# A change to a kernel

A Trainium2 kernel in raw Bass. Each change is traced through the code before it is run; then its result is given, and at the end why.

## The inputs

From the reference program:

~~~python
D_MODEL = 1024
BATCH = 1
SEQ = 1024
DEPTH = 1
CHUNK = 64
Q_BLOCK = 128
EPS = 1e-6
N_BRANCHES = 4
BRANCH_WIDTH = D_MODEL // 4
HEADS = 4
HEAD_DIM = BRANCH_WIDTH // HEADS
D_FF = 4 * D_MODEL
DN_DK = HEAD_DIM
DN_DV = HEAD_DIM
CONV_K = 4
MLA_NOPE = HEAD_DIM
MLA_ROPE = HEAD_DIM // 2
MLA_V = HEAD_DIM
MLA_Q_LORA = D_MODEL // 4
MLA_KV_LORA = D_MODEL // 8
ROPE_THETA = 10000.0
GLA_DK = HEAD_DIM // 2
GLA_DV = HEAD_DIM
GLA_RANK = 16
GLA_TAU = 16.0
FOX_DH = HEAD_DIM
IN_SIZES = (
    HEADS * (2 * DN_DK + DN_DV), HEADS * DN_DV, HEADS, HEADS,
    MLA_Q_LORA, MLA_KV_LORA, MLA_ROPE,
    HEADS * GLA_DK, HEADS * GLA_DK, HEADS * GLA_DV, HEADS * GLA_DV, GLA_RANK,
    HEADS * FOX_DH, HEADS * FOX_DH, HEADS * FOX_DH, HEADS,
)
IN_WIDTH = sum(IN_SIZES)
CTX_LEN = 256
GRID_W = 64
N_MIXERS = 4
BRANCH_W = D_MODEL // 2
MIX_W = N_MIXERS * BRANCH_W
HEAD_DIM_2 = 64
N_HEADS_A = BRANCH_W // HEAD_DIM_2
A_CONV = 4
RG_C = 8.0
B_CONV = 3
C_CONV = 31
N_IN_SLOTS = 11
def setup_inputs(seed=0):
    out = dict(first_inputs(seed))
    for name, value in second_inputs(seed + 1).items():
        if name != "x":
            out[name + "_2"] = value
    return out
def setup_inputs(seed=0):
    import zlib
    import numpy as np
    out = dict(_drawn_inputs(seed))
    spreads = {}
    factors = {'mla_q_norm': 5.526,
     'mla_kv_norm': 3.896,
     'ctx_2': 46.04,
     'mod_b_2': 3.359,
     'norm_g_2': 4.476,
     'a_br_2': 59.477,
     'a_bi_2': 42.465,
     'c_ln_g_2': 174.918,
     'c_ln_b_2': 200.0,
     'c_pw_b_2': 200.0,
     'd_b_2': 37.552,
     'd_scale_2': 8.0,
     'gla_gate_bias': 5.248,
     'c_ctx_2': 8.0}
    for name, (base, spread) in spreads.items():
        noise = np.random.default_rng([zlib.crc32(name.encode()), seed]).standard_normal(out[name].shape)
        drawn = base * np.exp(spread * noise) if base else spread * noise
        out[name] = jnp.asarray(drawn.astype(out[name].dtype))
    for name, factor in factors.items():
        out[name] = (out[name] * factor).astype(out[name].dtype)
    return out
~~~

## The kernel

This version passes the check below. Parts that the changes do not touch are left out, as marked.

~~~python
from contextlib import ExitStack
import numpy as np
import concourse.bass as bass
from concourse import mybir
F32 = mybir.dt.float32
F32R = mybir.dt.float32r
ALU = mybir.AluOpType
ACT = mybir.ActivationFunctionType
AX_X = mybir.AxisListType.X
P = 128
S = 1024
D = 1024
KT = D // P
HALF = 512
NH = S // HALF
BLK = S // P
HEADS, DH = 4, 64
CH = 64
# ... lines 19 to 23 left out
GRID_W = 64
# ... lines 25 to 28 left out
        self.c, self.engine, self.sem, self.base = c, engine, c.steps[engine], c.base[engine]
        self.at, self.count, self.order, n = {}, {}, [], 0
# ... lines 31 to 43 left out
    def value(self, name, k=None, i=0):
        return i * self.n + (self.base + self.place(name, k))
# ... lines 46 to 48 left out
    def step(self, name):
        assert self.order[self.next] == name, (self.engine, self.order[self.next], name)
        self.next = (self.next + 1) % self.n
        return self.sem
# ... lines 53 to 71 left out
        self.psum = ctx.enter_context(nc.psum_tensor("psum", [P, 8, HALF], F32))
# ... lines 73 to 298 left out
class EarlyGates:
# ... lines 300 to 309 left out
    def begin(self, n, hidden, bank, then=None):
        c = self.c
        self.ready = c.ahead is not None
        assert not self.ready or c.ahead == (self.weights.tensor.name, self.first, KT)
        assert n % 2 == 0
        self.n, self.hidden, self.bank, self.following = n, hidden, bank, then
        c.ahead = then and (then[0].tensor.name, then[1], then[2])
        self.u0, self.l0, self.f0, self.h0 = c.units, list(c.loads), self.first, self.halves
        c.units += n
        c.loads = [x + n // 2 for x in c.loads]
        self.first += n
        self.halves += n
        self.planned = 0
        self.programs = {}
        return self
    def take(self, portions):
        start = self.planned
        self.planned += portions
        assert self.planned <= PORTIONS * self.n
        return start
    def _run(self, name, program, eng, upto):
# ... lines 331 to 334 left out
        while state[1] is not None and state[1] <= upto:
            state[1] = next(state[0], None)
    def pe(self, eng, upto):
        self._run("pe", self.pe_program, eng, upto - 1)
    def act(self, eng, upto):
        self._run("act", self.act_program, eng, upto)
    def dve(self, eng, upto):
        self._run("dve", self.dve_program, eng, upto)
    def sp(self, eng, upto):
        self._run("sp", self.sp_program, eng, upto)
    def pe_program(self, pe):
        c, nc = self.c, self.nc
        for u in range(self.n):
            s = u % 2
            for h in range(NH):
                half = 2 * u + h
                bank = self.bank(half)
                for k in range(KT):
                    yield KT * half + k
                    if k == 0 and h == 0:
                        pe.wait_ge(c.low_ready, self.u0 + u + 1)
                    if k == 0 and self.h0 + half:
                        same = [n for n in range(half) if self.bank(n) == bank]
                        pe.wait_ge(self.copied, 2 * self.h0 + (same[-1] + 1 if same else 0))
                    at = slice(k * P, (k + 1) * P)
                    for n, (wp, xp) in enumerate(((0, 0), (0, 1), (1, 0))):
                        mm = nc.tensor.matmul(c.psum[:, bank, :], c.parts[:, s, wp, at],
                                              self.hidden[:, k, xp, h * HALF:(h + 1) * HALF],
# ... lines 363 to 365 left out
    def act_program(self, act):
# ... lines 367 to 373 left out
        def keep(u, h):
            half = 2 * self.h0 + 2 * u + h
# ... lines 376 to 379 left out
            if half >= 2:
                act.wait_ge(self.stored[h], 16 * (half // 2))
# ... lines 382 to 439 left out
        for name, (program, at) in self.programs.items():
# ... lines 441 to 482 left out
    dma, vecs = Steps(c, "dma", [("load", 48)]), Steps(c, "vec", [("eps", 2)])
# ... lines 484 to 498 left out
def norm_input(nc, c, t, hidden):
    with ExitStack() as ctx:
# ... lines 501 to 505 left out
        half = BLK // NH
        act = Steps(c, "act", [("square", half), "root", ("square_1", half), "root_1",
                               ("high", KT * NH)])
        vecs = Steps(c, "vec", ["rstd", ("scaled", half), "rstd_1", ("scaled_1", half),
                                ("low", KT * NH)])
        pes = Steps(c, "pe", [("turned", KT * NH)])
# ... lines 512 to 516 left out
        with nc.Block() as block:
# ... lines 518 to 525 left out
            def _(a):
                for h in range(NH):
                    for b in range(half):
# ... lines 529 to 534 left out
                        at = half * h + b
# ... lines 536 to 539 left out
                    blocks = slice(half * h, half * h + half)
                    nc.scalar.activation(root[:, blocks], ss[:, blocks], ACT.Sqrt, scale=1.0 / D,
                                         bias=c.eps[:, 0:1]).then_inc(act.step("root" + tag[h]), 1)
                for g in range(KT * NH):
                    h, k = g // KT, g % KT
                    a.wait_ge(pes.sem, pes.value("turned", g))
                    nc.scalar.activation(hidden[:, k, 0, h * HALF:(h + 1) * HALF],
# ... lines 547 to 552 left out
            def _(v):
                for h in range(NH):
                    blocks = slice(half * h, half * h + half)
# ... lines 556 to 559 left out
                    for b in range(half * h, half * h + half):
                        nc.vector.tensor_scalar(x[:, b, :], x[:, b, :], rstd[:, b:b + 1], None,
                                                ALU.mult).then_inc(vecs.step("scaled" + tag[h]), 1)
                for g in range(KT * NH):
# ... lines 564 to 566 left out
                    nc.vector.scalar_tensor_tensor(
                        hidden[:, k, 1, cols], c.psum[:, g % 4, :], vec(c, "norm_mix_pre", k),
                        hidden[:, k, 0, cols].bitcast(F32), ALU.mult, ALU.subtract).then_inc(
# ... lines 570 to 575 left out
            def _(p):
                for g in range(KT * NH):
# ... lines 578 to 582 left out
                    for q in range(half):
                        mm = nc.tensor.transpose(c.psum[:, g % 4, q * P:(q + 1) * P],
                                                 x[:, half * h + q, k * P:(k + 1) * P], c.ident[:])
# ... lines 586 to 588 left out
def project(nc, c, weights, first, n_units, hidden, out, then=None, act_epilogue=None,
# ... lines 590 to 593 left out
    gemm(nc, c, weights, n_units, KT, lambda k, part, h: hidden[:, k, part, h * HALF:(h + 1) * HALF],
# ... lines 595 to 603 left out
        self.row = c.sb("mod_row", [P, D], ctx=ctx)
        self.sums = c.sb("mod_sums", [P, 2, 3 * KT, 2], ctx=ctx)
# ... lines 606 to 610 left out
        self.vecs = Steps(c, "vec", [f"product{m}" for m in range(n)]
                          + ["whole0", "whole1", "mod", "scale", "times", "plus", "gate"])
# ... lines 613 to 652 left out
        c, nc, vecs, mod = self.c, self.nc, self.vecs, self.sums[:, 0, :, :]
# ... lines 654 to 670 left out
def tokens_to_channels(nc, c, o_tok, o, early, portions, gate, gain):
    with ExitStack() as ctx:
# ... lines 673 to 678 left out
        vecs = Steps(c, "vec", ["sums", "rstd", "scaled", ("out", 4)])
        pes = Steps(c, "pe", [("turned", 4)])
        view = o_tok.rearrange("p b (h d) -> p (b h) d", d=DH)
        e = early.take(portions)
        half, whole = e + portions // 2, e + portions
        with nc.Block() as block:
            @block.scalar
            def _(a):
                nc.scalar.activation(sq[:], view, ACT.Square).then_inc(act.step("square"), 1)
                a.wait_ge(vecs.sem, vecs.value("sums"))
                nc.scalar.activation(root[:], ss[:], ACT.Sqrt, scale=1.0 / DH,
                                     bias=c.eps[:, 0:1]).then_inc(act.step("root"), 1)
                early.act(a, half)
# ... lines 692 to 714 left out
            def _(p):
                early.pe(p, half)
# ... lines 717 to 730 left out
    pes = Steps(c, "pe", [("turned", 4)])
    vecs = Steps(c, "vec", [("kept", 4)])
# ... lines 733 to 752 left out
DN_MASKS = 10
def delta_net(nc, c, t, hidden, small, early, merged_ctx):
    with ExitStack() as ctx:
        proj = c.sb("dn_projected", [P, 8, S], ctx=ctx)
        o_tok = c.sb("dn_out_tokens", [P, BLK + 1, 256], ctx=ctx)
        with ExitStack() as inner:
# ... lines 759 to 761 left out
            masks = c.sb("dn_masks", [P, DN_MASKS, CH], ctx=inner)
            select = c.sb("dn_row_selectors", [P, 10, P], ctx=inner)
            project(nc, c, t["w_in"], 2, 8, hidden, proj, early.then())
            early.begin(14, hidden,
                        lambda half: 7 if 8 <= half < 25 else 6 + half % 2, (t["w_in"], 10, KT))
            delta_net_inputs(nc, c, t, proj, rows, g_tok, small, padded_rows, masks, select, early)
            delta_net_chunks(nc, c, t, proj, padded_rows, g_tok, o_tok, masks, select, early)
# ... lines 769 to 773 left out
def delta_net_inputs(nc, c, t, proj, rows, g_tok, small, padded_rows, masks, select, early):
    with ExitStack() as ctx:
# ... lines 776 to 785 left out
        vecs = Steps(c, "vec", ["zero", ("conv", 24), "rstd", "relu", "soft", "g", "gc", "to_end",
                                ("unit", 4), ("g_tok", 2)])
        pes = Steps(c, "pe", ["sums", ("spread", 4), ("turned", 2)])
# ... lines 789 to 794 left out
        g0 = early.take(64)
        with nc.Block() as block:
            @block.sync
            def _(sp):
                for dst, src in ((head_sums[:], t["head_sums"]),
                                 (restart[:], t["restart"].partition_broadcast(P)),
                                 (head_rows[0:8], t["head_rows"]), (select[:], t["selectors"]),
                                 (masks[:], t["dn_masks"])):
# ... lines 803 to 821 left out
                a.wait_ge(pes.sem, pes.value("sums"))
# ... lines 823 to 936 left out
def delta_net_chunks(nc, c, t, proj, rows, g_tok, o_tok, masks, select, early):
    with ExitStack() as ctx:
        def sb(name, *shape):
            return c.sb("dn_" + name, [P, *shape], ctx=ctx)
        ks, qs, kb, kbe, kt, vb = (sb(n, 2, P) for n in
# ... lines 942 to 961 left out
        pes = Steps(c, "pe", [("kk", 4), "tok", ("qk_odd", 2)]
                    + sum([[(f"a_inverse{n}", 2)]
                           + ([carried["pe"][n]] if n < 5 else [("next_rows", 2)])
                           + ([(f"grow{n}", 2)] if n < 5 else []) + [(f"grow_turned{n}", 2)]
                           for n in levels], []) + [("uw", 4)])
# ... lines 967 to 984 left out
        act, vecs = Steps(c, "act", a_spec), Steps(c, "vec", v_spec)
# ... lines 986 to 992 left out
        ps = c.psum
# ... lines 994 to 1029 left out
        def new_state(half):
            q = slice(64 * half, 64 * half + 64)
# ... lines 1032 to 1045 left out
        e = early.take(PORTIONS * BLK)
        with nc.Block() as block:
# ... lines 1048 to 1051 left out
            def _(g):
# ... lines 1053 to 1056 left out
                def body(i, par):
                    for n in levels:
# ... lines 1059 to 1061 left out
                        nc.gpsimd.tensor_tensor(
                            heads(a_lev[:, n - 1, :]), a_t[:], over_heads(masks[:, 3 + n, :]),
# ... lines 1064 to 1102 left out
            def _(v):
# ... lines 1104 to 1110 left out
                def spread_first(i):
# ... lines 1112 to 1119 left out
                    tt(dec_t[:], dec[:], over_heads(masks[:, 0, :]), ALU.add).then_inc(
                        vecs.step(f"upper.{i}"), 1)
                def spread_rest(i):
                    cols, par = slice(i * P, (i + 1) * P), i % 2
                    tt(dec[:], dec[:], over_heads(masks[:, 1, :]), ALU.add).then_inc(
                        vecs.step(f"lower.{i}"), 1)
                    tt(vb[:], proj[:, 4:6, cols], beta, ALU.mult).then_inc(
# ... lines 1127 to 1138 left out
                def body(i, par):
# ... lines 1140 to 1147 left out
                    tt(a_0[:], a_0[:], over_heads(masks[:, 2, :]), ALU.mult).then_inc(
                        vecs.step(f"a_level0.{i}"), 1)
                    v.wait_ge(vecs.sem, made("a_level0", i))
                    tt(inv[:], over_heads(masks[:, DN_MASKS - 1, :]), a_0[:], ALU.subtract).then_inc(
                        vecs.step(f"inverse0.{i}"), 1)
                    tt(inv_t[:], a_t[:], over_heads(masks[:, 3, :]),
                       ALU.mult).then_inc(vecs.step(f"a_level0t.{i}"), 1)
                    v.wait_ge(vecs.sem, made("a_level0t", i))
                    tt(inv_t[:], over_heads(masks[:, DN_MASKS - 1, :]), inv_t[:],
# ... lines 1157 to 1197 left out
            def _(p):
                mm = nc.tensor.matmul
                spread_rows(slice(0, P), lambda: first_rows)
                def body(i, par):
# ... lines 1202 to 1224 left out
                    for n, src in enumerate((kbe, kt, vb)):
# ... lines 1226 to 1252 left out
                            else:
                                p.wait_ge(act.sem, acted("values_tok", i))
                            read(j, before).then_inc(pes.step(f"read{j}"), 1)
                        elif n < LEVELS - 1:
                            p.wait_ge(vecs.sem, made(f"v_new{j}", i))
                            add(j, before).then_inc(pes.step(f"add{j}"), 1)
                        else:
                            p.wait_ge(act.sem, acted("out", i))
                            spread_rows(slice((i + 1) * P, (i + 2) * P),
                                        lambda: pes.step("next_rows"))
                        early.pe(p, g + 5 + 2 * n)
                        p.wait_ge(act.sem, acted(f"a_inverse{n}", i))
                        p.wait_ge(vecs.sem, made("qk_even" if n == 1 else f"turned{n - 1}", i))
                        if n < LEVELS - 1:
                            for h in range(HEADS):
                                for r in chunks:
                                    last = mm(ps[r, 4, one_head(h)], inv_t[r, h, :],
                                              prod[r, h, :], start=True, stop=True)
                                    if h == HEADS - 1:
                                        last.then_inc(pes.step(f"grow{n}"), 1)
                        for h in range(HEADS):
                            for r in chunks:
                                last = mm(ps[r, 5, one_head(h)], prod[r, h, :], inv_t[r, h, :],
                                          start=True, stop=True)
                                if h == HEADS - 1:
                                    last.then_inc(pes.step(f"grow_turned{n}"), 1)
                        early.pe(p, g + 6 + 2 * n)
                    p.wait_ge(vecs.sem, made(f"turned{LEVELS - 1}", i))
                    p.wait_ge(act.sem, acted("values_tok", i))
                    for h in range(HEADS):
                        for r in chunks:
                            mm(ps[r, 3, one_head(h)], inv_t[r, place(h), :],
                               vb_tok[r, one_head(h)], start=True, stop=True)
                    for h in range(HEADS):
                        for j, r in enumerate(chunks):
                            last = mm(ps[hp(h), 4 + j, one_head(h // 2)], tok[r, one_head(h)],
                                      inv_t[r, place(h), :], start=True, stop=True)
                            if h >= 2:
                                last.then_inc(pes.step("uw"), 1)
                blocks(p, body)
        for s in (pes, pool):
            s.end(BLK)
        act.end()
        vecs.end()
        pes = Steps(c, "pe", ["read0", "add0", "read1", "add1"])
        vecs = Steps(c, "vec", ["v_new0", "fade0", "state_a0", "state_b0", "v_new1"])
        act = Steps(c, "act", ["out"])
        par = (BLK - 1) % 2
        e = early.take(6)
        with nc.Block() as block:
            @block.tensor
            def _(p):
                read(0, par).then_inc(pes.step("read0"), 1)
                early.pe(p, e + 2)
                p.wait_ge(vecs.sem, vecs.value("v_new0"))
                add(0, par).then_inc(pes.step("add0"), 1)
                early.pe(p, e + 4)
                p.wait_ge(vecs.sem, vecs.value("state_b0"))
                read(1, par).then_inc(pes.step("read1"), 1)
                early.pe(p, e + 6)
                p.wait_ge(vecs.sem, vecs.value("v_new1"))
                add(1, par).then_inc(pes.step("add1"), 1)
            @block.vector
            def _(v):
                v.wait_ge(pes.sem, pes.value("read0"))
                new_values(0, par).then_inc(vecs.step("v_new0"), 1)
                fade(0, par).then_inc(vecs.step("fade0"), 1)
                v.wait_ge(pes.sem, pes.value("add0"))
                v.wait_ge(vecs.sem, vecs.value("fade0"))
                new_state(0).then_inc(vecs.step("state_a0"), 1)
                new_state(1).then_inc(vecs.step("state_b0"), 1)
                v.wait_ge(pes.sem, pes.value("read1"))
                new_values(1, par).then_inc(vecs.step("v_new1"), 1)
            @block.scalar
            def _(a):
                a.wait_ge(pes.sem, pes.value("add1"))
                nc.scalar.copy(o_tok[:, BLK, :], ps[:, 1, 256:512]).then_inc(act.step("out"), 1)
        for s in (act, vecs, pes):
            s.end()
def gated_linear(nc, c, t, hidden, small, early, out):
# ... lines 1333 to 1339 stand in the diff
            v_tok = c.sb("gla_value_tokens", [P, BLK, 256], ctx=inner)
            channels_to_tokens(nc, c, proj[:, 2:4, :], v_tok)
            q_in, k_in, k_tail = (c.sb(n, [P, S], ctx=inner)
                                  for n in ("gla_q_in", "gla_k_in", "gla_k_tail"))
            ends = c.sb("gla_chunk_decay", [P, S // CH], ctx=inner)
            gated_linear_inputs(nc, c, t, proj, small, q_in, k_in, k_tail, ends, early)
            gated_linear_chunks(nc, c, t, q_in, k_in, k_tail, ends, v_tok, o_tok, early)
        tokens_to_channels(nc, c, o_tok, out, early, 16, proj[:, 4:6, :], vec(c, "gla_norm"))
        early.end()
def gated_linear_inputs(nc, c, t, proj, small, q_in, k_in, k_tail, ends, early):
    with ExitStack() as ctx:
        restart = c.sb("gla_chunk_restart", [P, S], ctx=ctx)
        gate_up = c.sb("gla_gate_up", [32, P], ctx=ctx)
        soft = c.sb("gla_softplus", [P, S], ctx=ctx)
        b = c.sb("gla_log_decay", [P, S], ctx=ctx)
        act = Steps(c, "act", ["abs", "exp", "ln", "grow", "shrink", "tail"])
        vecs = Steps(c, "vec", ["neg", "log", "sum", "to_end", "ends", "q_in", "k_in", "k_tail"])
        pes = Steps(c, "pe", ["gate"])
# ... lines 1358 to 1371 stand in the diff
                p.wait_ge(c.steps["dma"], d0 + 32)
                for h in range(NH):
                    mm = nc.tensor.matmul(c.psum[:, h, :], gate_up[:],
# ... lines 1375 to 1381 stand in the diff
                a.wait_ge(pes.sem, pes.value("gate"))
                nc.scalar.activation(soft[:], c.banks(0), ACT.Abs, bias=bias).then_inc(
                    act.step("abs"), 1)
                a.wait_ge(act.sem, act.value("abs"))
                nc.scalar.activation(soft[:], soft[:], ACT.Exp, scale=-1.0).then_inc(
# ... lines 1387 to 1393 stand in the diff
                nc.scalar.activation(k_in[:], b[:], ACT.Exp, scale=-tau).then_inc(
                    act.step("shrink"), 1)
# ... lines 1396 to 1402 stand in the diff
                v.wait_ge(act.sem, act.value("abs"))
                nc.vector.tensor_scalar(b[:], c.banks(0), vec(c, "gla_gate_bias"),
                                        0.0, ALU.add, ALU.min).then_inc(vecs.step("neg"), 1)
                v.wait_ge(vecs.sem, vecs.value("neg"))
                v.wait_ge(act.sem, act.value("ln"))
                nc.vector.tensor_tensor(soft[:], b[:], soft[:], ALU.subtract).then_inc(
                    vecs.step("log"), 1)
                v.wait_ge(vecs.sem, vecs.value("log"))
                v.wait_ge(c.steps["dma"], d0 + 32)
                nc.vector.tensor_tensor_scan(b[:], restart[:], soft[:], 0.0,
                                             ALU.mult, ALU.add).then_inc(vecs.step("sum"), 1)
                v.wait_ge(vecs.sem, vecs.value("sum"))
                chunks = b[:].rearrange("p (n m) -> p n m", m=CH)
                nc.vector.tensor_tensor(
                    k_tail[:].rearrange("p (n m) -> p n m", m=CH),
                    chunks[:, :, CH - 1:CH].broadcast_to([P, S // CH, CH]), chunks, ALU.subtract).then_inc(
                    vecs.step("to_end"), 1)
                v.wait_ge(act.sem, act.value("grow"))
                nc.vector.tensor_copy(
                    ends[:], q_in[:].rearrange("p (n m) -> p n m", m=CH)[:, :, CH - 1]).then_inc(
                    vecs.step("ends"), 1)
                v.wait_ge(vecs.sem, vecs.value("ends"))
                nc.vector.scalar_tensor_tensor(q_in[:], q_in[:], GDK ** -0.5,
                                               proj[:, 0, :], ALU.mult, ALU.mult).then_inc(
                    vecs.step("q_in"), 1)
                v.wait_ge(act.sem, act.value("shrink"))
                nc.vector.tensor_tensor(k_in[:], k_in[:], proj[:, 1, :], ALU.mult).then_inc(
                    vecs.step("k_in"), 1)
# ... lines 1431 to 1437 stand in the diff
    with ExitStack() as ctx:
        def sb(name, *shape):
            return c.sb("gla_" + name, [P, *shape], ctx=ctx)
        masks = sb("masks", P + 256)
        qb, kb, tb, vb = sb("q_block", P), sb("k_block", P), sb("tail_block", P), sb("v_block", 256)
        attn, tail_tok, added = sb("attention", HEADS, P), sb("tail_tokens", P), sb("added", 256)
        state = sb("state", 2, 256)
        act = Steps(c, "act", ["q", "v", "out"])
        vecs = Steps(c, "vec", ["k", "tail", "attn", "tail_tok", "added0", "state0", "added1",
                                "state1"])
        pes = Steps(c, "pe", ["attn", "turned", "kv0", "kv1", "read0", "read1", "out"])
        d0 = c.base["dma"]
        c.base["dma"] += 16
# ... lines 1451 to 1469 stand in the diff
                        "p b n -> p (b n)")).then_inc(act.step("v"), 1)
# ... lines 1471 to 1477 stand in the diff
                v.wait_ge(c.steps["pool"], z0 + 1)
                for i in range(BLK):
                    v.wait_ge(pes.sem, pes.value_before("turned", i))
                    nc.vector.tensor_copy(kb[:], k_in[:, bass.ds(i * P, P)]).then_inc(
                        vecs.step("k"), 1)
                    nc.vector.tensor_copy(tb[:], k_tail[:, bass.ds(i * P, P)]).then_inc(
                        vecs.step("tail"), 1)
                    v.wait_ge(pes.sem, pes.value("turned", i=i))
                    v.wait_ge(pes.sem, pes.value_before("out", i))
                    nc.vector.tensor_tensor(
# ... lines 1488 to 1513 stand in the diff
                    for h in range(HEADS):
                        r = slice(32 * h, 32 * h + 32)
                        last = mm(ps[:, h, 0:P], kb[r, :], qb[r, :], start=True, stop=True)
                    last.then_inc(pes.step("attn"), 1)
# ... lines 1518 to 1531 stand in the diff
                        r = slice(CH * j, CH * j + CH)
                        if j:
                            p.wait_ge(vecs.sem, vecs.value("state0", i=i))
                        mm(ps[r, 7, 0:256], qb[:, r], state[:, j, :],
                           start=True, stop=False, skip_group_check=True).then_inc(
                            pes.step(f"read{j}"), 1)
                    p.wait_ge(vecs.sem, vecs.value("attn", i=i))
                    for h in range(HEADS):
                        to = slice(64 * h, 64 * h + 64)
                        last = mm(ps[:, 7, to], attn[:, h, :], vb[:, to], start=False,
                                  stop=(h == HEADS - 1), skip_group_check=True)
                    last.then_inc(pes.step("out"), 1)
        for s in (act, vecs, pes):
            s.end(BLK)
def latent_attention(nc, c, t, hidden, small, early, out):
    with ExitStack() as ctx:
        v_tok = c.sb("mla_value_tokens", [P, BLK, 256], ctx=ctx)
        q, k = (c.sb(n, [P, HEADS, S], ctx=ctx) for n in ("mla_q", "mla_k"))
        with ExitStack() as inner:
            latent = c.sb("mla_latent", [P, 3, S], ctx=inner)
            project(nc, c, t["w_in"], 10, 3, hidden, latent)
            early.begin(6, hidden, lambda half: 7 if half >= 4 else 6 + half % 2,
                        (t["w_in"], 13, KT))
            latent_inputs(nc, c, t, latent, small, q, k, v_tok, early)
        attend(nc, c, t, 0, 96, q, k, v_tok, out, early, 64)
        early.end()
def latent_inputs(nc, c, t, latent, small, q, k, v_tok, early):
    with ExitStack() as ctx:
        sq, root, turned = q[:, 0:3, :], k[:, 2:4, :], k[:, 3, :]
        rope = c.sb("mla_rope", [P, S], ctx=ctx)
        w_q = c.sb("mla_w_q", [P, 2, HEADS * P], ctx=ctx)
        w_kv = c.sb("mla_w_kv", [P, 512], ctx=ctx)
        act = Steps(c, "act", [("square", 3), ("root", 2), ("k", HEADS), ("plain", HEADS),
                               ("k_pe", HEADS - 1)])
        e = early.take(32)
        vecs = Steps(c, "vec", ["pe_cos", "pe_sin", "pe", ("rstd", 2), ("unit", 3),
                                (("cos", "sin", "rot"), HEADS), ("v", 4)])
        pes = Steps(c, "pe", [("sums", 2), ("k", 2), ("q", HEADS), ("v", 4)])
        d0 = c.base["dma"]
        c.base["dma"] += 48
        cosr, sinr = slice(64, 96), slice(96, 128)
        scale = (DH + ROPE) ** -0.5
        with nc.Block() as block:
            @block.sync
            def _(sp):
                for dst, src in ((rope[:], t["rope"]), (w_q[:], t["mla_w_q"]),
                                 (w_kv[:], t["mla_w_kv"])):
                    sp.dma_start(dst, src).then_inc(c.steps["dma"], 16)
                early.sp(sp, e + 32)
            @block.scalar
            def _(a):
                for n in range(3):
                    nc.scalar.activation(sq[:, n, :], latent[:, n, :], ACT.Square).then_inc(
                        act.step("square"), 1)
                early.act(a, e)
                for n in range(2):
                    a.wait_ge(pes.sem, pes.value("sums", n))
                    nc.scalar.activation(root[:, n, :], c.banks(2 * n), ACT.Sqrt,
                                         scale=1.0 / (256 if n == 0 else 128),
                                         bias=c.eps[:, 0:1]).then_inc(act.step("root"), 1)
                early.act(a, e + 8)
                early.act(a, e + 16)
                for h in range(HEADS):
                    a.wait_ge(pes.sem, pes.value("k", h // 2))
                    r = slice(64 * (h % 2), 64 * (h % 2) + 64)
                    nc.scalar.copy(k[0:64, h, :], c.banks(4)[r, :]).then_inc(
                        act.step("k"), 1)
                early.act(a, e + 24)
                for h in range(HEADS):
                    a.wait_ge(pes.sem, pes.value("q", h))
                    nc.scalar.mul(q[0:64, h, :], c.banks(2 * (h % 2))[0:64, :],
                                   scale).then_inc(act.step("plain"), 1)
                a.wait_ge(vecs.sem, vecs.value("pe"))
                for h in range(1, HEADS):
                    if h == HEADS - 1:
                        a.wait_ge(vecs.sem, vecs.value("rot"))
                    nc.scalar.copy(k[cosr, h, :], k[cosr, 0, :]).then_inc(act.step("k_pe"), 1)
                early.act(a, e + 32)
            @block.vector
            def _(v):
# ... lines 1612 to 1700 left out
def forgetting_attention(nc, c, t, hidden, small, early, out):
    with ExitStack() as ctx:
        v_tok = c.sb("fox_value_tokens", [P, BLK, 256], ctx=ctx)
        q, k = (c.sb(n, [P, HEADS, S], ctx=ctx) for n in ("fox_q", "fox_k"))
        with ExitStack() as inner:
            proj = c.sb("fox_projected", [P, 6, S], ctx=inner)
            project(nc, c, t["w_in"], 19, 6, hidden, proj, early.then())
            early.begin(6, hidden, lambda half: 7 if half >= 4 else 6 + half % 2,
# ... lines 1709 to 1713 left out
def forgetting_inputs(nc, c, proj, small, q, k, out, early):
    with ExitStack() as ctx:
# ... lines 1716 to 1719 left out
        vecs = Steps(c, "vec", ["neg", "log", "sum"])
        pool = Steps(c, "pool", ["ones", "q_zero", "k_zero", "q_one", "k_one"])
        f, bias = small[:, 1, :], vec(c, "fox_f_bias")
        e = early.take(32)
# ... lines 1724 to 1787 left out
def attend(nc, c, t, which_mask, rows, q, k, v_tok, out, early, portions):
    with ExitStack() as ctx:
# ... lines 1790 to 1793 left out
        sums = c.sb("attention_sums", [P, BLK * HEADS], ctx=ctx)
# ... lines 1795 to 1812 left out
        pes, act = Steps(c, "pe", pe_spec), Steps(c, "act", act_spec)
        vecs = Steps(c, "vec", vec_spec)
        d0 = c.base["dma"]
        c.base["dma"] += 16
        e = early.take(portions)
        ends, at = [], 0
# ... lines 1819 to 1822 left out
        def upto(n):
# ... lines 1824 to 1826 left out
        with nc.Block() as block:
# ... lines 1828 to 1833 left out
            def _(a):
                for n in turns:
                    nk = (n // 4 + 1) * P
                    early.act(a, upto(n - 1))
# ... lines 1838 to 1851 left out
            def _(v):
# ... lines 1853 to 1867 left out
                for n in turns:
# ... lines 1869 to 1886 left out
                    if n >= 2:
                        early.dve(v, upto(n - 2))
# ... lines 1889 to 1891 left out
            def _(p):
# ... lines 1893 to 1931 left out
                for n in range(len(turns) + 1):
                    if n < last_turn:
                        score(n + 1)
                    early.pe(p, upto(n))
# ... lines 1936 to 1964 left out
        vecs = Steps(c, "vec", [("low", 8), ("kept", len(KEPT))])
# ... lines 1966 to 2022 left out
def split(nc, c, src, dst, wait=None, meanwhile=None):
    n = src.shape[1]
    act, vecs = Steps(c, "act", [("high", n)]), Steps(c, "vec", [("low", n)])
# ... lines 2026 to 2048 left out
    def __init__(self, nc, c, tiles, dst, order=None, wait=None):
        self.nc, self.c, self.tiles, self.dst, self.wait = nc, c, tiles, dst, wait
        self.order = order or list(range(len(tiles)))
        self.act = Steps(c, "act", [f"high{k}" for k in self.order])
        self.vecs = Steps(c, "vec", [f"low{k}" for k in self.order])
# ... lines 2054 to 2078 left out
    vecs = Steps(c, "vec", ["zero"])
# ... lines 2080 to 2133 left out
def mlp_rows(nc, c, t, y, w, hidden, times, plus):
    with ExitStack() as ctx:
# ... lines 2136 to 2151 left out
        for b in blocks:
# ... lines 2153 to 2156 left out
            first = [f"inverse1_{b}", f"scaled{b}", f"added{b}"]
# ... lines 2158 to 2162 left out
        vecs = Steps(c, "vec", v_spec + [(f"moved{BLK - 1}", KT), f"low{BLK - 1}"])
        at = {(2, 3): [("turn", 0)], (2, 6): [("own", 2)], (2, 7): [("turn", 1)]}
# ... lines 2165 to 2172 left out
        pes = Steps(c, "pe", order + [f"turn{BLK - 1}"])
        ps = c.psum
# ... lines 2175 to 2186 left out
        with nc.Block() as block:
            @block.sync
            def _(sp):
# ... lines 2190 to 2204 left out
                for b in blocks:
# ... lines 2206 to 2209 left out
                    sp.wait_ge(vecs.sem, vecs.value(f"added{b}"))
# ... lines 2211 to 2217 left out
            def _(a):
# ... lines 2219 to 2236 left out
                def turned_high(b):
                    a.wait_ge(vecs.sem, vecs.value(f"moved{b}"))
                    nc.scalar.copy(hidden[:, :, 0, columns(b)], turned(b)).then_inc(
# ... lines 2240 to 2247 left out
                def norm_second(b):
                    a.wait_ge(vecs.sem, vecs.value(f"added{b}"))
# ... lines 2250 to 2274 left out
            def _(v):
# ... lines 2276 to 2290 left out
                def residual(b):
# ... lines 2292 to 2296 left out
                    tt(rows(b), rows(b), result(b), ALU.add).then_inc(vecs.step(f"added{b}"), 1)
# ... lines 2298 to 2303 left out
                def turned_low(b):
                    v.wait_ge(act.sem, act.value(f"high{b}"))
                    tt(hidden[:, :, 1, columns(b)], turned(b),
                       hidden[:, :, 0, columns(b)].bitcast(F32),
# ... lines 2308 to 2330 left out
            def _(p):
                mm = nc.tensor.matmul
                def product(b, k):
                    for xp, wp in ((0, 0), (0, 1), (1, 0)):
                        for n in range(NH):
                            last = mm(ps[:, 2 * (b % 2) + n, :], hidden[:, k, xp, columns(b)],
# ... lines 2337 to 2366 left out
                for b in range(2, BLK):
                    p.wait_ge(vecs.sem, vecs.value(f"added{b - 2}"))
# ... lines 2369 to 2375 left out
                for u in range(2):
                    p.wait_ge(c.low_ready, u0 + KT + u + 1)
                    p.wait_ge(vecs.sem, vecs.value(f"added{BLK - 2 + u}"))
                    p.wait_ge(vecs.sem, vecs.value("low3"))
                    for k in range(KT):
                        if u and k == 5:
                            turn(BLK - 1)
                        for n, (wp, xp) in enumerate(((0, 0), (0, 1), (1, 0))):
                            mm(ps[:, 2 * u, :], c.parts[:, u, wp, columns(k)],
                               hidden[:, k, xp, 0:HALF], start=(k == 0 and n == 0),
# ... lines 2386 to 2388 left out
def branches(nc, c, t, merged_ctx):
    with ExitStack() as ctx:
        hidden = c.sb("hidden", [P, KT, 2, S], F32R, ctx=ctx)
        norm_input(nc, c, t, hidden)
        with ExitStack() as inner:
            small = c.sb("small_projections", [P, 2, S], ctx=inner)
            early = EarlyGates(nc, c, t, inner)
            project(nc, c, t["w_in"], 0, 2, hidden, small, (t["w_in"], 2, KT))
            plain = delta_net(nc, c, t, hidden, small, early, merged_ctx)
            latent_attention(nc, c, t, hidden, small, early, plain[:, 1])
            gated_linear(nc, c, t, hidden, small, early, plain[:, 2])
            forgetting_attention(nc, c, t, hidden, small, early, plain[:, 3])
    return plain, early
def merged_rows(nc, c, t, rows, h):
    merged = rows
    with ExitStack() as ctx:
# ... lines 2405 to 2424 left out
        vecs = Steps(c, "vec", [f"split{k}" for k in range(kept, KT)]
                     + sum([[f"inverse1_{b}", f"scaled{b}", f"added{b}"] + [f"low{b - 1}"] * (b > 0)
# ... lines 2427 to 2429 left out
        pes = Steps(c, "pe", [f"turned{b}" for b in range(BLK - 2)] + ["parts_free"]
                    + [f"turned{b}" for b in range(BLK - 2, BLK)])
        ps = c.psum
# ... lines 2433 to 2441 left out
        with nc.Block() as block:
            @block.sync
            def _(sp):
# ... lines 2445 to 2459 left out
                for b in blocks:
                    sp.wait_ge(vecs.sem, vecs.value(f"added{b}"))
                    store(c, sp, out_rows[:, b, :], rows[:, b, :])
            @block.scalar
            def _(a):
# ... lines 2465 to 2487 left out
                for b in blocks:
# ... lines 2489 to 2492 left out
                    a.wait_ge(vecs.sem, vecs.value(f"added{b}"))
# ... lines 2494 to 2502 left out
            def _(v):
# ... lines 2504 to 2523 left out
                for b in blocks:
# ... lines 2525 to 2529 left out
                    tt(rows[:, b, :], rows[:, b, :], work[:, 0, :], ALU.add).then_inc(
                        vecs.step(f"added{b}"), 1)
# ... lines 2532 to 2625 left out
        before = dict(zip(groups[1:], groups))
# ... lines 2627 to 2647 left out
        act, vecs = Steps(c, "act", a_spec), Steps(c, "vec", v_spec)
        pes = Steps(c, "pe", ["ctx_turned"] + [f"{kind}{n}" for n in tag for kind in ("r", "ig")])
# ... lines 2650 to 2935 left out
TAPS = 31
def two_convolutions(nc, c, t, h, y, tiles):
    half, group = TAPS // 2, 5
    order = [half] + [k for k in range(TAPS) if k != half]
    start3, start31 = VECTORS["b_conv_2"][0], VECTORS["c_conv_2"][0]
    with ExitStack() as ctx:
# ... lines 2942 to 2945 left out
        vecs = Steps(c, "vec", names[0:22] + ["cv"] + names[22:24] + ["left", "right"]
                     + names[24:27] + ["b", "out"] + names[27:])
# ... lines 2948 to 2953 left out
        def taps(dve, j, first, last):
            for n in range(first, last):
                x, to = y[:, j, :], y[:, MIX + j, :]
                w, s = weight(start31, j, TAPS, order[n]), order[n] - half
# ... lines 2958 to 2987 left out
        def on_act(act, q, _):
            j, q = q // group, q % group
            if q == 0:
                nc.scalar.activation(y[:, MIX + j, :], y[:, j, :], ACT.Copy,
                                     scale=weight(start31, j, TAPS, half)).then_inc(
# ... lines 2993 to 3022 left out
        vecs = Steps(c, "vec", [("centred", MIX), "rstd", ("normed", MIX)])
        pes = Steps(c, "pe", ["mean", "variance"])
# ... lines 3025 to 3069 left out
        act, vecs = Steps(c, "act", [("silu", MIX), ("high", MIX)]), Steps(c, "vec", [("low", MIX)])
# ... lines 3071 to 3114 left out
class Pooling:
    def __init__(self, nc, c, t, tiles, ctx):
        self.nc, self.c, self.t, self.tiles = nc, c, t, tiles
# ... lines 3118 to 3123 left out
        self.share = c.sb("pool_share", [P, S], ctx=ctx, side="right")
# ... lines 3125 to 3137 left out
        self.vecs = Steps(c, "vec", spec + ["bias3", "out3"])
        self.pes = Steps(c, "pe", [("product", MIX)])
        self.share_loaded, self.w_loaded = c.sem("pool_share_loaded"), c.sem("pool_weights_loaded")
        self.glu_loaded = c.sem("glu_result_loaded")
    def load(self, pool, glu_dram):
        pool.dma_start(self.w[:], self.t["d_w"]).then_inc(self.w_loaded, 16)
        for g in range(MIX):
            if g:
                pool.wait_ge(self.vecs.sem, self.vecs.value(f"mean{g - 1}"))
            pool.dma_start(self.share[:],
# ... lines 3148 to 3172 left out
        for step in {0: (0, 1, 2), 1: (3,), 2: (4,), 3: (5,), 4: (6,), 5: (7,)}.get(q, ()):
# ... lines 3174 to 3176 left out
    def pool(self, v, q):
# ... lines 3178 to 3210 left out
        share = self.share[:].rearrange("p (r w) -> p r w", w=GRID_W)
        mean = tall[:, 1, 0:self.rows, :]
        self.do(v, f"mean{g}", tt(mean, total, share, ALU.mult))
# ... lines 3214 to 3228 left out
def mixer_out(nc, c, t, y, tiles, pooling, x_ctx, final_ctx, gate):
# ... lines 3230 to 3232 left out
    with ExitStack() as ctx:
        parts = c.sb("mixed_parts", [P, KT, 2, S], F32R, ctx=ctx)
        def product(half, how, then, dve_per_unit=1, **options):
            gemm(nc, c, t["w_out_2"], KT, KT,
                 lambda k, p, n: parts[:, k, p, n * HALF:(n + 1) * HALF], first=KT * half,
# ... lines 3238 to 3273 left out
def final_norm(nc, c, t, y, gated, rows, rows_loaded):
    with ExitStack() as ctx:
# ... lines 3276 to 3279 left out
        pes = Steps(c, "pe", [("turned", BLK)])
        v_spec = []
        for b in range(BLK + 1):
            v_spec += [f"added{b}"] * (b < BLK) + [f"inverse{b - 1}", f"out{b - 1}"] * (b > 0)
        vecs = Steps(c, "vec", v_spec)
        act = Steps(c, "act", [(("square", "root"), BLK)])
        with nc.Block() as block:
            @block.tensor
            def _(p):
                for b in blocks:
                    if b >= 4:
                        p.wait_ge(vecs.sem, vecs.value(f"added{b - 4}"))
# ... lines 3292 to 3297 left out
            def _(a):
                for b in blocks:
                    a.wait_ge(vecs.sem, vecs.value(f"added{b}"))
# ... lines 3301 to 3306 left out
            def _(v):
                v.wait_ge(gain_loaded, 16)
                for b in range(BLK + 1):
                    if b < BLK:
                        v.wait_ge(pes.sem, pes.value("turned", b))
                        v.wait_ge(rows_loaded[b], 16)
                        nc.vector.tensor_tensor(rows[:, b, :], rows[:, b, :],
                                                c.banks(2 * (b % 4)), ALU.add).then_inc(
                                                    vecs.step(f"added{b}"), 1)
# ... lines 3316 to 3345 left out
        plain, early = branches(nc, c, t, merged_ctx)
# ... lines 3347 to 3367 left out
    at = dict(zip(names, np.cumsum((0, *sizes))[:-1]))
# ... lines 3369 to 3382 left out
def in_units(w, columns=None):
# ... lines 3384 to 3392 left out
def constants():
    i = np.arange(P)
    row, col = i[:, None], i[None, :]
# ... lines 3396 to 3401 left out
    masks = [np.where(chunk & (col >= row), 0, -1e30), np.where(chunk & (col <= row), 0, 1e30)]
    for level in range(LEVELS):
        b = 2 ** level
        m = (row // (2 * b) == col // (2 * b)) & (row // b % 2 == 1) & (col // b % 2 == 0)
        masks += [m, m.T] if level == 0 else [m.T]
    masks += [row == col]
    masks = [np.concatenate([m[:CH, :CH], m[CH:, CH:]]) for m in masks]
    select = np.zeros((P, 10, P), f)
    for kind in range(3):
        for pair in range(2):
            for half in range(2):
                select[32 * kind + place(2 * pair + half), 2 * kind + pair, 64 * half:64 * half + 64] = 1
    for h in range(HEADS):
        select[96 + h, 6 + h, :] = 1
    out = {
# ... lines 3417 to 3419 left out
        "dn_masks": np.ascontiguousarray(np.stack(masks).astype(f).transpose(1, 0, 2)),
# ... lines 3421 to 3434 left out
    kv = np.zeros((P, 256), f)
    for h in range(HEADS):
        kv[32 * h:32 * h + 32, 64 * h:64 * h + 64] = 1
    out["gla_masks"] = np.concatenate([upper, kv], axis=1)
# ... lines 3439 to 3446 left out
def lay_out(inputs):
# ... lines 3448 to 3516 left out
    kv = a["mla_w_kv_up"][0].reshape(P, HEADS, 2, DH).transpose(0, 2, 1, 3)
    out["mla_w_kv"] = kv.reshape(P, 512)
# ... lines 3519 to 3530 left out
~~~

## The check

Each version is built for the chip and then run in the instruction-level simulator with its race detector on. The run must end, and the outputs must be finite and agree with the reference within bounds. A version can fail by a data race, a semaphore race, a deadlock, NaN or inf, wrong values, a read of memory that it has not written, or a refusal by the build. The simulator fills memory that was never written with NaN and refuses most reads of bytes that still belong to an earlier tile.

## Change 1, to the kernel above

~~~diff
--- before.py
+++ after.py
@@ -1333,7 +1333,7 @@
     with ExitStack() as ctx:
         proj = c.sb("gla_projected", [P, 6, S], ctx=ctx)
         project(nc, c, t["w_in"], 13, 6, hidden, proj, early.then())
-        early.begin(6, hidden, lambda half: 4 if 2 <= half < 10 else 4 + half % 2,
+        early.begin(6, hidden, lambda half: 4 + 2 * (half % 2),
                     (t["w_in"], 19, KT))
         o_tok = c.sb("gla_out_tokens", [P, BLK, 256], ctx=ctx)
         with ExitStack() as inner:
@@ -1358,14 +1358,14 @@
         d0 = c.base["dma"]
         c.base["dma"] += 32
         tau = 1.0 / 16
-        e = early.take(16)
+        e = early.take(28)
         with nc.Block() as block:
             @block.sync
             def _(sp):
                 sp.dma_start(restart[:], t["restart"].partition_broadcast(P)).then_inc(
                     c.steps["dma"], 16)
                 sp.dma_start(gate_up[:], t["gla_gate_up"]).then_inc(c.steps["dma"], 16)
-                early.sp(sp, e + 16)
+                early.sp(sp, e + 28)
             @block.tensor
             def _(p):
                 early.pe(p, e + 4)
@@ -1375,7 +1375,7 @@
                                           small[0:32, 1, h * HALF:(h + 1) * HALF], start=True,
                                           stop=True)
                 mm.then_inc(pes.step("gate"), 1)
-                early.pe(p, e + 16)
+                early.pe(p, e + 28)
             @block.scalar
             def _(a):
                 bias = vec(c, "gla_gate_bias")
@@ -1387,7 +1387,7 @@
                     act.step("exp"), 1)
                 a.wait_ge(act.sem, act.value("exp"))
                 nc.scalar.activation(soft[:], soft[:], ACT.Ln, bias=1.0).then_inc(act.step("ln"), 1)
-                early.act(a, e + 8)
+                early.act(a, e + 16)
                 a.wait_ge(vecs.sem, vecs.value("sum"))
                 nc.scalar.activation(q_in[:], b[:], ACT.Exp, scale=tau).then_inc(
                     act.step("grow"), 1)
@@ -1396,7 +1396,7 @@
                 a.wait_ge(vecs.sem, vecs.value("to_end"))
                 nc.scalar.activation(k_tail[:], k_tail[:], ACT.Exp, scale=tau).then_inc(
                     act.step("tail"), 1)
-                early.act(a, e + 16)
+                early.act(a, e + 28)
             @block.vector
             def _(v):
                 early.dve(v, e)
@@ -1431,7 +1431,7 @@
                 v.wait_ge(act.sem, act.value("tail"))
                 nc.vector.tensor_tensor(k_tail[:], k_tail[:], proj[:, 1, :],
                                         ALU.mult).then_inc(vecs.step("k_tail"), 1)
-                early.dve(v, e + 16)
+                early.dve(v, e + 28)
         for s in (act, vecs, pes):
             s.end()
 def gated_linear_chunks(nc, c, t, q_in, k_in, k_tail, ends, v_tok, o_tok, early):
@@ -1451,19 +1451,21 @@
         z0 = c.base["pool"]
         c.base["pool"] += 1
         ps = c.psum
-        e = early.take(KT * BLK)
+        blocks_share = 52
+        upto = [blocks_share * i // BLK for i in range(BLK + 1)]
+        e = early.take(blocks_share)
         with nc.Block() as block:
             @block.sync
             def _(sp):
                 sp.dma_start(masks[:], t["gla_masks"]).then_inc(c.steps["dma"], 16)
-                early.sp(sp, e + KT * BLK)
+                early.sp(sp, e + blocks_share)
             @block.gpsimd
             def _(g):
                 nc.gpsimd.memset(state[:], 0.0).then_inc(c.steps["pool"], 1)
             @block.scalar
             def _(a):
                 for i in range(BLK):
-                    early.act(a, e + KT * i)
+                    early.act(a, e + upto[i])
                     a.wait_ge(pes.sem, pes.value_before("out", i))
                     nc.scalar.copy(qb[:], q_in[:, bass.ds(i * P, P)]).then_inc(act.step("q"), 1)
                     nc.scalar.copy(vb[:], v_tok[:, bass.ds(i, 1), :].rearrange(
@@ -1471,7 +1473,7 @@
                     a.wait_ge(pes.sem, pes.value("out", i=i))
                     nc.scalar.copy(o_tok[:, bass.ds(i, 1), :].rearrange(
                         "p b n -> p (b n)"), ps[:, 7, 0:256]).then_inc(act.step("out"), 1)
-                early.act(a, e + KT * BLK)
+                early.act(a, e + blocks_share)
             @block.vector
             def _(v):
                 v.wait_ge(c.steps["dma"], d0 + 16)
@@ -1488,26 +1490,26 @@
                         attn[:], ps[:, 0:4, 0:P], over_heads(masks[:, 0:P]), ALU.mult).then_inc(vecs.step("attn"), 1)
                     nc.vector.tensor_copy(tail_tok[:], ps[:, 0, P:2 * P]).then_inc(
                         vecs.step("tail_tok"), 1)
+                    v.wait_ge(pes.sem, pes.value("kv1", i=i))
                     for j in range(2):
-                        v.wait_ge(pes.sem, pes.value(f"kv{j}", i=i))
                         if j:
                             v.wait_ge(vecs.sem, vecs.value("state0", i=i))
                         nc.vector.tensor_tensor(
-                            added[:], ps[:, 5 + j, 0:256], masks[:, P:], ALU.mult).then_inc(vecs.step(f"added{j}"), 1)
+                            added[:], ps[:, 5, 256 * j:256 * j + 256], masks[:, P:], ALU.mult).then_inc(vecs.step(f"added{j}"), 1)
                         v.wait_ge(vecs.sem, vecs.value(f"added{j}", i=i))
                         if j:
                             v.wait_ge(pes.sem, pes.value("read0", i=i))
                         nc.vector.scalar_tensor_tensor(
                             state[:, 1 - j, :], state[:, j, :], ends[:, bass.ds(2 * i + j, 1)],
                             added[:], ALU.mult, ALU.add).then_inc(vecs.step(f"state{j}"), 1)
-                    early.dve(v, e + KT * i)
-                early.dve(v, e + KT * BLK)
+                    early.dve(v, e + upto[i])
+                early.dve(v, e + blocks_share)
             @block.tensor
             def _(p):
                 p.wait_ge(c.steps["pool"], z0 + 1)
                 for i in range(BLK):
                     mm = nc.tensor.matmul
-                    g = e + KT * i
+                    g, share = e + upto[i], upto[i + 1] - upto[i]
                     early.pe(p, g + 3)
                     p.wait_ge(act.sem, act.value("q", i=i))
                     p.wait_ge(vecs.sem, vecs.value("k", i=i))
@@ -1518,14 +1520,14 @@
                     p.wait_ge(vecs.sem, vecs.value("tail", i=i))
                     nc.tensor.transpose(ps[:, 0, P:2 * P], tb[:], c.ident[:]).then_inc(
                         pes.step("turned"), 1)
-                    early.pe(p, g + 6)
+                    early.pe(p, g + 5)
                     p.wait_ge(vecs.sem, vecs.value("tail_tok", i=i))
                     p.wait_ge(act.sem, act.value("v", i=i))
                     for j in range(2):
                         r = slice(CH * j, CH * j + CH)
-                        mm(ps[:, 5 + j, 0:256], tail_tok[r, :], vb[r, :],
+                        mm(ps[:, 5, 256 * j:256 * j + 256], tail_tok[r, :], vb[r, :],
                            start=True, stop=True).then_inc(pes.step(f"kv{j}"), 1)
-                    early.pe(p, g + 8)
+                    early.pe(p, g + share)
                     p.wait_ge(act.sem, act.value_before("out", i))
                     p.wait_ge(vecs.sem, vecs.value_before("state1", i))
                     for j in range(2):
~~~

### Trace

1. The hunks in order:
- `gated_linear`: early banks change from 4/5 (4 alone for halves 2 to 9) to `4 + 2 * (half % 2)`, that is 4 and 6.
- `gated_linear_inputs`: share 16 becomes 28 on SP, PE, ACT and DVE. The first ACT stop moves from 8 to 16.
- `gated_linear_chunks`: share 64 becomes 52, with stops `upto`.
- ACT, SP and DVE stops follow `upto`.
- DVE waits once for `kv1`, then reads `ps[:, 5, 256 * j:256 * j + 256]` instead of bank 5+j.
- PE runs early work to g+3, g+5 and g+share. Both kv products go to bank 5, columns 0:256 and 256:512.

2. Portions. Each half has KT = 8 portions, so six units hold 96. The old sum is 16+64+16 = 96 and the new sum is 28+52+16 = 96. `upto` is 0, 6, 13, 19, 26, 32, 39, 45, 52. The shares alternate 6 and 7, so g+3, g+5 and g+share never go backwards. `tokens_to_channels` still gets portions 80 to 95, which are halves 10 and 11.

3. Does bank 6 meet another user? In the inputs block the gate product uses banks 0 and 1. In the chunks, attention uses 0 to 3, kv now uses 5, and the output uses 7. Bank 6 has lost its kv1 user. The transposes in `tokens_to_channels` are on unprinted lines. `delta_net` runs early work with half 26 on bank 6 and 27 on bank 7. After its 64+128+6 = 198 portions, these halves fall in the remaining work, though that call is unprinted. Nothing printed puts another access on bank 6.

4. Can early work overwrite a half before it is copied? `same` for half 4 is [0, 2], so PE waits for `2 * self.h0 + 3`, the copy of half 2. For half 5 it waits for the copy of half 3. The wait follows the new map. The copy's source bank is on a left-out ACT line; the map is passed in as `self.bank`.

5. Can that wait hang? PE in trip i reaches at most 28+upto[i]+7. A half h starting at 8h needs the copy of half h-2, complete at 8(h-1), which is below 28+upto[i]. ACT has reached that at the trip's start. Trip 0: half 4 starts at portion 32 and needs half 2, finished at 24; ACT is at 28. Middle, trip 4: PE covers 54 to 59, half 7 starts at 56 and needs half 5, finished at 48; ACT is at 54. Last, trip 7: PE covers 73 to 79 and starts no half. In the inputs, half 2 starts at 16 after the gate product has been issued, so ACT can get past `gate` and make its copies.

6. Can `low_ready` hang? Unit 2 starts at portion 32, which now lies in trip 0 before kv. DVE reached 28 in the inputs block. In the old code PE waited for unit 2 at the start of trip 2, before attention, when DVE had reached 24. So the low part must lie at or before 24. The new stops before units 2, 3 and 4 are 28, 41 and 60, against 24, 40 and 56 by the same reasoning. ACT is at 28, 47 and 60. The exact placement of the high parts is left out; the printed stops show no cycle.

7. Is DVE's read of bank 5 ordered against PE? `v.wait_ge(pes.sem, pes.value("kv1", i=i))` covers both products, since PE issues kv0 before kv1 and the Trainium skill's TensorE page states that matmuls complete in program order. kv1 needs only `tail_tok` and `v`, both produced earlier, so no cycle arises. The next trip's kv waits for `tail_tok`, whose DVE instruction is issued after `state1`'s, itself after the wait on `added1`. The previous reads have therefore completed. PE against DVE closes.

8. Does kv1's `start=True` damage kv0? It clears bits over bank 5, not data. kv0 is a finished group and receives no further addition, and the columns are disjoint. Each output is 256 fp32, so the two fill exactly 2 KiB. The accumulation rule closes this place.

9. Are the two PE writes legal beside each other? `r = slice(CH * j, CH * j + CH)` gives contraction rows 0:64 for j=0 and 64:128 for j=1, in `mm(..., tail_tok[r, :], vb[r, :])`. These are two distinct row tiles. Both outputs start at partition 0 and cover 128 partitions, so both write all four quadrants of bank 5. No wait or other matmul lies between them. The Trainium skill's PSUM page says that two TensorE writes from different row tiles of one tiling mode into one bank × quadrant raise `PSUM_COLLISION`, disjoint columns of a bank do not help, and software must order them. Matmul queue order does not separate concurrent tiles.

10. Does the surrounding code meet the same condition elsewhere? Attention uses row tiles 32h with output `ps[:, h, 0:P]`, a bank per row tile, although 4×128 columns would fit one bank. `uw` writes bank `4 + j` with rows `chunks[j]`, again a bank per row tile. `grow` shares bank 4 across r, but its output partitions are r too, so the quadrants differ. The old kv wrote bank 5+j. Only the new kv pair joins different row tiles on one bank and the same quadrants with nothing to order them.

11. Does the pair overlap on every trip? The waits on `tail_tok` and `v` precede the j loop. kv0 and kv1 are adjacent in trips 0 to 7, each streaming 256 columns. The increment on kv0 is not waited on by PE. Nothing orders their writes beyond the queue.

12. Weighing: the portion counts, copy waits and DVE reads close as far as the printed lines show. The one open fault is the unordered pair of row-tile writes into bank 5, present from the first trip. It should be reported as a PSUM bank conflict; the remaining doubt is whether the simulator checks two PE writes against each other.

Verdict before the run: it fails with a data race (chance of passing: 30 in 100).

### Result

The version failed with a data race.

~~~text
PsumBankConflict: PSUM bank conflict (core 0): PE WRITE(psum) and the earlier PE WRITE(psum) both use PSUM bank 5, partitions 0-31, and nothing orders them: the earlier instruction is PE instruction #4071 and engine PE is only synchronized with PE instructions through #4064. PSUM collision: two Tensor Engine matmuls from different row tiles (stationary operands at SBUF partitions 0 and 64, tiling mode 64x128) write the same PSUM bank quadrant (partitions 0-127 and 0-127) without ordering. The PE array runs different row tiles of one tiling mode concurrently; on trn2 this is NRT error 1004 (PSUM_COLLISION) at 4 or more fp32 columns per matmul and silently wrong sums at 1-2 columns.
Prior Instruction I-7190 :  PE Matmult wait:S[act_steps]>=233 out=[dt.float32@psum_set+2560:[[4096, 128], [1, 256]]] in=[dt.float32@gla_v_block_set:[[256, 64], [1, 256]], dt.float32@gla_tail_tokens_set:[[128, 64], [1, 128]]] start_tensor_calc=True stop_tensor_calc=True tile_size=(64, 128) tile_position=(0, 0)  update:S[pe_steps]++1
Current Instruction I-7191 :  PE Matmult out=[dt.float32@psum_set+2816:[[4096, 128], [1, 256]]] in=[dt.float32@gla_v_block_set+16384:[[256, 64], [1, 256]], dt.float32@gla_tail_tokens_set+8192:[[128, 64], [1, 128]]] start_tensor_calc=True stop_tensor_calc=True tile_size=(64, 128) tile_position=(64, 0)  update:S[pe_steps]++1
~~~

## Trying a fix

Step 9 found this: #4071 is `kv0` and the current instruction is `kv1`, stationary operands at SBUF partitions 0 and 64, both in bank 5. PE is synchronized only through #4064. PE must wait for `kv0` before `kv1`; that keeps bank 6 free for early work.

~~~diff
--- before.py
+++ after.py
@@ -1526,4 +1526,6 @@
                     for j in range(2):
                         r = slice(CH * j, CH * j + CH)
+                        if j:
+                            p.wait_ge(pes.sem, pes.value("kv0", i=i))
                         mm(ps[:, 5, 256 * j:256 * j + 256], tail_tok[r, :], vb[r, :],
                            start=True, stop=True).then_inc(pes.step(f"kv{j}"), 1)
~~~

The wait counts the increment attached to `kv0` itself, so its write is complete before the second row tile starts. It asks only for an earlier PE instruction, adds no increment and cannot close a cycle. The next trip's `kv0` already follows this trip's `kv1` through DVE and `tail_tok`. What remains is a fault the first one hid: the moved early stops or bank 6 against left-out lines. That risk looks small. Chance of passing: 88 in 100.

The patched version passed the check.

The pass confirms that waiting for `kv0` removes the reported conflict, and that the schedule on banks 4 and 6 runs in the simulator; the patched version was not run on a chip. The patch cures the fault by real order and keeps both products in bank 5. It gives up any overlap of the two row tiles. The printed lines show no other place to mend.

## Why change 1 failed

The deciding rule is in the Trainium skill's PSUM page: row tiles of one tiling mode may not write one bank × quadrant unordered, even at disjoint columns. Before the change `ps[:, 5 + j, 0:256]` protected the pair through separate banks, without any wait.

A chip would be harmed too: at 256 columns that page and the message both give error 1004. This kernel on a chip: not run.

The trace in hindsight. The forecast was right and for the real cause. Step 9 decided it; steps 10 and 11 supported it. Step 6 is false in one number: "The new stops before units 2, 3 and 4 are 28, 41 and 60" for DVE. Portion 64 is issued in trip 5 by `early.pe(p, g + 5)`, since g = 60, and DVE by then has passed only trip 4's `early.dve(v, e + upto[i])`, which is 28+26 = 54, below the old 56. The patched version keeps this schedule and passed, so it does not deadlock in the simulator. Steps 3, 4 and 6 rested partly on left-out lines, and step 10's "Only the new kv pair" covers printed lines alone. The result settles step 12's doubt: the checker does compare two PE writes.

To carry over. When a change packs matmul outputs into one PSUM bank, compare the start partitions of their stationary operands: different row tiles of one tiling mode writing the same quadrants need separate banks or real ordering, even with disjoint columns.
